# A change to a kernel

A Trainium2 kernel in raw Bass. Each change is traced through the code before it is run; then its result is given, and at the end why.

## The inputs

From the reference program:

~~~python
D_MODEL = 1024
BATCH = 1
SEQ = 512
DEPTH = 1
HEAD_DIM = 64
NSA_HEADS = 6
NSA_KV_HEADS = 2
NSA_GROUP = NSA_HEADS // NSA_KV_HEADS
CMP_BLOCK = 32
CMP_STRIDE = 16
CMP_HIDDEN = 256
SLC_BLOCK = 64
SLC_TOPN = 8
WIN = 512
NSA_QB = 64
FORCE_SCORE = 1e9
DIL_PAIRS = ((128, 1), (512, 4), (2048, 16))
DIL_HPG = 2
DIL_HEADS = DIL_HPG * len(DIL_PAIRS)
DIL_QB = 128
HG_HEADS = 4
HG_DIM = 64
HG_CHUNK = 64
LB_TINY = 1e-30
D_FF = 4 * D_MODEL
PLE_DIM = 256
EPS = 1e-6
NEG = -1e30
NSA_Q_W = NSA_HEADS * HEAD_DIM
NSA_KV_W = NSA_KV_HEADS * HEAD_DIM
DIL_W = DIL_HEADS * HEAD_DIM
HG_W = HG_HEADS * HG_DIM
IN_WIDTHS = (NSA_Q_W,) + (NSA_KV_W,) * 6 + (3 * NSA_HEADS,) + (DIL_W,) * 3 + (HG_W,) * 4
IN_TOTAL = sum(IN_WIDTHS)
MIX_W = NSA_Q_W + DIL_W + HG_W
kernel_name = 'hybrid_nsa_dilated_hgrn2_parallel'
_drawn_inputs = setup_inputs
def setup_inputs(seed: int = 0) -> dict:
    key = jax.random.key(seed)
    ks = jax.random.split(key, 18)
    f32 = jnp.float32
    def nrm(k, shape, fan_in):
        return jax.random.normal(k, shape, f32) * (fan_in ** -0.5)
    def gain(k, shape):
        return 1.0 + 0.05 * jax.random.normal(k, shape, f32)
    return {
        'x': jax.random.normal(ks[0], (BATCH, SEQ, D_MODEL), f32),
        'p': jax.random.normal(ks[1], (DEPTH, BATCH, SEQ, PLE_DIM), f32),
        'w_in': nrm(ks[2], (DEPTH, D_MODEL, IN_TOTAL), D_MODEL),
        'w_out': nrm(ks[3], (DEPTH, MIX_W, D_MODEL), MIX_W),
        'cmp_pos': 0.02 * jax.random.normal(ks[4], (DEPTH, 2, CMP_BLOCK, HEAD_DIM), f32),
        'cmp_w1': nrm(ks[5], (DEPTH, 2, CMP_BLOCK * HEAD_DIM, CMP_HIDDEN), CMP_BLOCK * HEAD_DIM),
        'cmp_w2': nrm(ks[6], (DEPTH, 2, CMP_HIDDEN, HEAD_DIM), CMP_HIDDEN),
        'hg_lb': 0.1 * jax.random.normal(ks[7], (DEPTH, HG_W), f32),
        'g_pre_mix': gain(ks[8], (DEPTH, D_MODEL)),
        'g_post_mix': gain(ks[9], (DEPTH, D_MODEL)),
        'g_pre_mlp': gain(ks[10], (DEPTH, D_MODEL)),
        'g_post_mlp': gain(ks[11], (DEPTH, D_MODEL)),
        'w_up': nrm(ks[12], (DEPTH, D_MODEL, D_FF), D_MODEL),
        'w_down': nrm(ks[13], (DEPTH, D_FF, D_MODEL), D_FF),
        'g_ple': gain(ks[14], (DEPTH, D_MODEL)),
        'w_ple_gate': nrm(ks[15], (DEPTH, D_MODEL, D_MODEL), D_MODEL),
        'w_ple_proj': nrm(ks[16], (DEPTH, PLE_DIM, D_MODEL), PLE_DIM),
    }
def setup_inputs(seed=0):
    import zlib
    import numpy as np
    out = dict(_drawn_inputs(seed))
    spreads = {}
    factors = {'cmp_pos': 6.727, 'g_ple': 23.925}
    for name, (base, spread) in spreads.items():
        noise = np.random.default_rng([zlib.crc32(name.encode()), seed]).standard_normal(out[name].shape)
        drawn = base * np.exp(spread * noise) if base else spread * noise
        out[name] = jnp.asarray(drawn.astype(out[name].dtype))
    for name, factor in factors.items():
        out[name] = (out[name] * factor).astype(out[name].dtype)
    return out
~~~

## The kernel

This version passes the check below. Parts that the changes do not touch are left out, as marked.

~~~python
import concourse.bass as bass
from concourse import mybir
from contextlib import ExitStack
import numpy as np
P = 128
SEQ, DM, DFF, PLE = 512, 1024, 4096, 256
TT = SEQ // P
KT = DM // P
HD = 64
NH, NKV, NG = 6, 2, 3
CB, CS, NC, NCP = 32, 16, 31, 32
DIL = 4
HGH = 4
MIX_ORDER = (0, 1, 2, 6, 7, 3, 4, 5)
PAN = 2048
EPS = 1e-6
NEG = -1e30
X_SPLIT = -40.0
LOG_TINY = float(np.log(1e-30))
N_IN = 18
G_PT = N_IN
G_PLE = G_PT + 1
G_OUT = G_PLE + 1
G_MLP = G_OUT + 4
EIGHTHS = 8
G_GATE = G_MLP + 4 * EIGHTHS
N_PANELS = G_GATE + 4
C_NQ, C_KC, C_KS, C_VS, C_KW, C_VW, C_GT = 0, 384, 640, 768, 896, 1024, 1152
C_DQ, C_DK, C_DV, C_HQ, C_HF, C_HI, C_HG = 1170, 1554, 1938, 2322, 2578, 2834, 3090
# ... lines 30 to 32 left out
TB_NSA = TB_D12 + 2 * 256
TB_CMP = TB_NSA + NH * SEQ
TB_RST = TB_CMP + NKV * TT * NG * NCP
TB_W = TB_RST + SEQ
LEVELS = (2, 4, 8, 16, 32, 64, 128)
HGC = 64
def slopes():
    n = 12
    s = (2.0 ** (-8.0 * np.arange(1, n + 1) / n)).reshape(-1, 4)
    return s[:, 2:].reshape(-1).astype(np.float32), s[:, :2].reshape(-1).astype(np.float32)
# ... lines 43 to 68 left out
def level_masks():
    s, q = np.arange(P)[:, None], np.arange(P)[None, :]
    m = [(s // L == q // L) & (q // (L // 2) == s // (L // 2) + 1) for L in LEVELS]
    return np.stack(m, 1).astype(np.int32)
def build(nc, xn, wst, gpre, gvec, gpost, pos, w2, ctab, lmask, eye, out):
    fp32, f32r, i32 = mybir.dt.float32, mybir.dt.float32r, mybir.dt.int32
    ALU, ACT, AX = mybir.AluOpType, mybir.ActivationFunctionType, mybir.AxisListType
    ctx = ExitStack()
    with ctx:
        def sb(name, shape, dt):
            return ctx.enter_context(nc.sbuf_tensor(name, shape, dt))
        def sem(name):
            return ctx.enter_context(nc.semaphore(name))
        raw = sb("raw", [P, 2, PAN], fp32)
        Whi = sb("Whi", [P, 2, PAN], f32r)
        Wlo = sb("Wlo", [P, 2, PAN], f32r)
# ... lines 85 to 88 left out
        AW = 26500
        arena = sb("arena", [P, AW], fp32)
        PB = [ctx.enter_context(nc.psum_tensor(f"bank{i}", [P, 512], fp32)) for i in range(8)]
        at = [0]
        def take(n):
            a = at[0]
            at[0] += n
            assert at[0] <= AW, at[0]
            return a
        def view(a, n):
            return arena[:, a:a + n]
        tab = view(take(TB_W), TB_W)
        aT = take(11 * SEQ)
        T = view(aT, 11 * SEQ).rearrange("p (j t) -> p j t", t=SEQ)
        Q0, KS, KW, DQ0, DK0 = 0, 3, 4, 5, 8
        V = view(take(5 * SEQ), 5 * SEQ).rearrange("p (v j e) -> p v j e", v=5, e=P)
        VS, VW, DV0 = 0, 1, 2
        HG = view(take(1024), 1024).rearrange("p (i c) -> p i c", i=TT)
# ... lines 107 to 112 left out
        CHN = view(take(512), 512).rearrange("p (b j) -> p b j", b=2)
        HQ = view(aX, 1024).rearrange("p (j t) -> p j t", j=2)
        HF = view(aX + 1024, 1024).rearrange("p (j t) -> p j t", j=2)
        HI = view(aX + 2048, 1024).rearrange("p (i c) -> p i c", i=TT)
        tA, tB, tC, tD = (view(aX + 3072 + 1024 * n, 1024) for n in range(4))
        AD = view(aX + 7168, 2048).rearrange("p (h i t) -> p h i t", h=HGH, i=TT)
        AO = view(aT + DQ0 * SEQ, 3072).rearrange("p (h b t) -> p h b t", h=HGH, t=P)
        PT = view(aX, 8192).rearrange("p (a b j t) -> p a b j t", a=2, b=2, j=TT)
        SR = view(aX + 8192, 4 * SEQ).rearrange("p (a n) -> p a n", a=4)
        PC = view(aX, 768)
        PCT = HG.rearrange("p i c -> p (i c)").rearrange("p (k t) -> p k t", k=NKV)
        DPT = view(aX, 2 * 768).rearrange("p (a b t) -> p a b t", a=2, t=P)
        DSR = view(aX + 1536, 3 * 768).rearrange("p (a n) -> p a n", a=3)
        XN = view(aX, 4096).rearrange("p (i n) -> p i n", i=TT)
# ... lines 127 to 129 left out
        KCV = view(aC, 1024).rearrange("p (b t) -> p b t", b=2)
        KD = view(aC + 1024, 1024).rearrange("p (b a u) -> p b a u", b=2, a=2)
        CT = view(aC, 1984).rearrange("p (b m k n) -> p b m k n", b=2, m=16, k=NKV)
        CA = view(aC + 2048, 1024).rearrange("p (b k u) -> p b k u", b=2, k=NKV)
        GS = view(aC, 1024)
        CHS = view(aC + 1024, 512)
        CHa = take(2 * 2 * 62)
        CH = view(CHa, 248).rearrange("p (b j n) -> p b j n", b=2, j=2)
        PR = view(TB_NSA, 4096).rearrange("p (i n) -> p i n", i=TT)
        assert TB_NSA + 4096 <= TB_W
        at[0] = TB_W
        H = view(take(4096), 4096).rearrange("p (i n) -> p i n", i=TT)
        Y = view(take(4096), 4096).rearrange("p (i n) -> p i n", i=TT)
        GB = view(take(2048), 2048).rearrange("p (a n) -> p a n", a=2)
# ... lines 144 to 170 left out
        raw_in = [sem("raw_in0"), sem("raw_in1")]
# ... lines 172 to 180 left out
        hi_done = sem("hi_done")
        lo_done = sem("lo_done")
# ... lines 183 to 208 left out
        hg_ev = sem("hg_ev")
# ... lines 210 to 223 left out
        cs_ev = sem("cs_ev")
        cs_exp = sem("cs_exp")
        cs_p = sem("cs_p")
        ct_mm = sem("ct_mm")
        ct_ev = sem("ct_ev")
        s_mm = sem("s_mm")
        s_ev = sem("s_ev")
        p_exp = sem("p_exp")
        p_done = sem("p_done")
        t_mm = sem("t_mm")
        t_ev = sem("t_ev")
        pv_done = sem("pv_done")
        ds_mm = sem("ds_mm")
        ds_ev = sem("ds_ev")
        dp_exp = sem("dp_exp")
        dp_done = sem("dp_done")
        dt_mm = sem("dt_mm")
        dt_ev = sem("dt_ev")
        dpv_done = sem("dpv_done")
        y_mm = sem("y_mm")
        y_ev = sem("y_ev")
        eps_set = sem("eps_set")
        y_sq = sem("y_sq")
        y_first = sem("y_first")
        y_gain = sem("y_gain")
# ... lines 249 to 270 left out
        def t_job(g, c, dst, scale=1.0):
            jobs.append((g, "T", c, P, None, dst, scale))
        def b_job(g, w, t, parts):
            jobs.append((g, "B", 0, w, t, parts, 1.0))
# ... lines 275 to 292 left out
        t_job(13, P, dv[0])
        t_job(14, 0, dv[1])
        for g in range(2):
            jobs.append((15, "X", 0, P, g, V[:, DV0 + 1 + g], 1.0))
        for j in range(2):
            t_job(15, j * P, T[:, DQ0 + j, :], -HD ** -0.5)
        t_job(16, 0, T[:, DQ0 + 2, :], -HD ** -0.5)
        t_job(16, P, T[:, DK0, :])
        for j in range(2):
            t_job(17, j * P, T[:, DK0 + 1 + j, :])
        panel_jobs = {g: [n for n, j in enumerate(jobs) if j[0] == g] for g in range(N_IN)}
        jobs_by = [sum(1 for j in jobs if j[0] <= g) for g in range(N_IN)]
        LEVEL_AT = {0: 4, 1: 6, 2: 8, 3: 9, 4: 10, 5: 11, 6: 12, 7: 13, 8: 14, 9: 15}
        steps = [("norm0",), ("scale0",), ("split", 1)]
        for g in range(N_IN):
            steps.append(("gemm", g))
            here = [lev for lev in LEVEL_AT if LEVEL_AT[lev] == g]
            if here:
                steps.append(("level_mm", here[0]))
            if g == 10:
                steps.append(("gates",))
            if g == 11:
                steps.append(("cmp_mlp",))
            if g == 15:
                steps.append(("hg_values",))
            if g == 16:
                steps.append(("cmp_scores",))
            if g == 3:
                steps.append(("cmp_im2col",))
            if g + 2 < G_PLE:
                steps.append(("split", g + 2))
            if g == 1:
                steps.append(("decay",))
            if g == 2:
# ... lines 327 to 330 left out
        PAIRS = (3, 5, 7, 9)
        def last_use(g):
            if g in PAIRS:
                return half_done, PAIRS.index(g) + 1
            if g < N_IN:
                return job_done, jobs_by[g]
            if g < G_OUT:
                return y_mm, 8
            if g < G_MLP:
                c = g - G_OUT
                return (half_done, 5 + c // 2) if c % 2 == 0 else (y_mm, 8 + 2 * c + 2)
            if g < G_GATE:
                q = g - G_MLP
                e, c = q // 4, q % 4
                return (up_mm, 4 * e + 2 * c + 2) if c < 2 else (dn_mm, 8 * e + 4 * (c - 2) + 4)
            c = g - G_GATE
            return (half_done, 7 + c // 2) if c % 2 == 0 else (gt_mm, 2 * c + 2)
        NLEV = 10
        HGB = (4, 5, 6, 7)
        rows = [(h, b, i) for h in range(NH) for b in range(2) for i in range(TT)]
        ROWB, TRB, OB = (0, 1, 2), (3, 4, 5), (6, 7)
        drows = [(r, hh) for r in range(DIL) for hh in range(2)]
        block = ctx.enter_context(nc.Block())
        @block.sync
        def _(sp):
            def load_panel(g):
                if g >= 2:
                    sp.wait_ge(lo_done, g - 1)
                sp.dma_start(raw[:, g % 2, :], wst[g]).then_inc(raw_in[g % 2], 16)
            for t in range(TT):
                sp.dma_start(XN[:, t, :], xn[t * P:(t + 1) * P, :]).then_inc(x_in[t], 16)
# ... lines 362 to 366 left out
            for g in range(2, G_OUT + 2):
                load_panel(g)
                if g == 5:
                    sp.wait_ge(kd_done, 1)
                    for b in range(2):
                        for par in range(2):
                            for k in range(NKV):
                                sp.dma_start(CA[par * HD:(par + 1) * HD, b, k, :],
                                             KD[k * HD:(k + 1) * HD, b, par, :]).then_inc(cmp_in, 16)
            sp.wait_ge(dpv_done, len(drows))
            sp.wait_ge(mix_lo, KT)
            sp.dma_start(H, xn.rearrange("(i p) n -> p i n", p=P)).then_inc(res_in, 16)
# ... lines 379 to 382 left out
            with sp.Fori(0, EIGHTHS // 2) as i:
                for c in range(8):
                    sp.wait_ge(lo_done, G_MLP + 2 + c - 1 + i * 8)
                    sp.dma_start(raw[:, (G_MLP + c) % 2, :],
                                 wst[bass.ds(G_MLP + 2 + c + i * 8, 1), :, :].rearrange("o p n -> (o p) n")
                                 ).then_inc(raw_in[(G_MLP + c) % 2], 16)
            for g in range(G_GATE + 2, N_PANELS):
                load_panel(g)
# ... lines 391 to 397 left out
        def _(pool):
            nc.gpsimd.memset(eps, EPS).then_inc(eps_set, 1)
            pool.dma_start(gvec_s[:, :, :], gvec).then_inc(small_in, 16)
            pool.dma_start(pos_s[:, :, :], pos).then_inc(small_in, 16)
            pool.dma_start(w2s, w2).then_inc(small_in, 16)
            pool.wait_ge(raw_in[0], 16)
            pool.dma_start(tab, ctab).then_inc(tab_in, 16)
            for u in (Uhi, Ulo):
                nc.gpsimd.memset(u[:, 3, 448:512].bitcast(fp32), 0.0).then_inc(z_done, 1)
            nc.gpsimd.memset(kcT, 0.0).then_inc(z_done, 1)
            nc.gpsimd.memset(vcR, 0.0).then_inc(z_done, 1)
            pool.wait_ge(job_evac, jobs_by[2])
            nc.gpsimd.tensor_copy(KD, KCV.rearrange("p b (u a) -> p b a u", a=2)).then_inc(kd_done, 1)
            pool.wait_ge(hg_k, 1)
            nc.gpsimd.memset(boff, 0.0).then_inc(off_seq, 1)
            done = 1
            bl = blk.rearrange("p (j c) -> p j c", j=2)
            for m, half in enumerate((1, 2, 4)):
                bo = boff[:, m * 16:(m + 1) * 16].rearrange("p (j c) -> p j c", j=2)
                for c0 in range(0, 8, 2 * half):
                    todo = [(c, bl[:, :, c], None if c == c0 + half - 1 else bo[:, :, c + 1])
                            for c in range(c0 + half - 1, c0 - 1, -1)]
                    todo += [(c, bl[:, :, c - 1], bo[:, :, c - 1]) for c in range(c0 + half + 1, c0 + 2 * half)]
                    for c, own, before in todo:
                        pool.wait_ge(off_seq, done)
                        if before is None:
                            nc.gpsimd.tensor_copy(bo[:, :, c], own).then_inc(off_seq, 1)
                        else:
                            nc.gpsimd.tensor_tensor(bo[:, :, c], own, before, ALU.add).then_inc(off_seq, 1)
                        done += 1
            pool.wait_ge(off_seq, done)
            nc.gpsimd.memset(warm, 0.0).then_inc(off_done, 1)
            pool.wait_ge(h_done, TT)
            nc.gpsimd.memset(Y, 0.0).then_inc(dn_ev, 1)
            for t in range(TT):
                pool.wait_ge(y_sq, 12 + t + 1)
                yv = Y[:, t, 512:1024]
                nc.gpsimd.tensor_tensor(yv, yv, GB[:, 1, 512:1024], ALU.mult).then_inc(y_gain2, 1)
        @block.scalar
        def _(act):
            seq = [0]
            def link(ins):
                seq[0] += 1
                ins.then_inc(act_seq, 1)
                act.wait_ge(act_seq, seq[0])
            def hi(g, count=None):
                act.wait_ge(raw_in[g % 2], 16 * (g // 2 + 1) if count is None else count)
                if count is None and g >= 2:
                    act.wait_ge(*last_use(g - 2))
                nc.scalar.activation(Whi[:, g % 2, :], raw[:, g % 2, :], ACT.Copy).then_inc(hi_done, 1)
            for step in steps:
                if step[0] == "norm0":
# ... lines 450 to 461 left out
                elif step[0] == "scale0":
                    act.wait_ge(gain_in, 16)
                    act.wait_ge(raw_in[0], 16)
                    for m in range(2):
                        nc.scalar.activation(Whi[:, 0, m * 1024:(m + 1) * 1024], raw[:, 0, m * 1024:(m + 1) * 1024],
                                             ACT.Copy).then_inc((w_hi, hi_done)[m], 1)
                        for k in range(4 * m, 4 * m + 4):
                            act.wait_ge(x_turned, k + 1)
# ... lines 470 to 473 left out
                elif step[0] == "gemm":
                    for n in panel_jobs[step[1]]:
# ... lines 476 to 480 left out
                        if kind == "B":
                            for a, (c, cw, part) in enumerate(dst):
# ... lines 483 to 485 left out
                                ins = nc.scalar.activation(part, piece, ACT.Copy)
                            ins.then_inc(job_evac, 1)
                            continue
                        if kind == "H":
                            src = src[0:2 * NC, 0:256]
                        elif kind == "X":
                            src = src.rearrange("p (r e) -> p r e", e=P)
                        nc.scalar.activation(dst, src, ACT.Copy, scale=scale).then_inc(job_evac, 1)
                elif step[0] == "decay":
                    act.wait_ge(hx, 1)
# ... lines 496 to 504 left out
                elif step[0] == "level_start":
                    for lev in (1, 2):
                        act.wait_ge(arg_done, lev)
                        nc.scalar.activation(tA, tA, ACT.Exp).then_inc(dec_done, 1)
                elif step[0] == "level" and step[1] < 9:
                    act.wait_ge(arg_done, step[1] + 1)
                    nc.scalar.activation(tA, tA, ACT.Exp).then_inc(dec_done, 1)
                elif step[0] == "cmp_im2col":
                    act.wait_ge(ct_done, 1)
                    nc.scalar.activation(Uhi[:, :, :].rearrange("p a t -> p (a t)")[:, 0:1984],
                                         view(aC, 1984), ACT.Copy).then_inc(ct_hi, 1)
                elif step[0] == "gates":
                    act.wait_ge(job_evac, jobs_by[10])
# ... lines 518 to 521 left out
                elif step[0] == "cmp_mlp":
                    act.wait_ge(chT_mm, 1)
                    nc.scalar.activation(view(CHa, 248), PB[7][:, 0:248], ACT.Copy).then_inc(chT_ev, 1)
                elif step[0] == "hg_values":
                    for a in range(2):
                        act.wait_ge(hgo_mm, a + 1)
                        nc.scalar.activation(tA[:, a * 512:(a + 1) * 512], PB[HGB[a]][:, :], ACT.Copy).then_inc(hgo_ev, 1)
                    act.wait_ge(hx, 4)
                    nc.scalar.activation(hgs, hgs, ACT.Sqrt).then_inc(hy, 1)
                elif step[0] == "hg_mix":
                    for j in range(2):
                        act.wait_ge(mixT_mm, j + 1)
                        nc.scalar.activation(Xhi[:, 6 + j, :], PB[HGB[2 + j]][:, :], ACT.Copy).then_inc(mix_hi, 1)
                elif step[0] == "cmp_scores":
                    act.wait_ge(cs_ev, 1)
                    nc.scalar.activation(PC, PC, ACT.Exp, scale=-1.0).then_inc(cs_exp, 1)
                elif step[0] == "cmp_turn":
                    for k in range(NKV):
                        act.wait_ge(ct_mm, k + 1)
                        nc.scalar.activation(PCT[0:96, k, :], PB[4 + k][0:96, :], ACT.Copy).then_inc(ct_ev, 1)
                elif step[0] == "nsa":
                    def t_copy(n):
                        h, b, i = rows[n]
                        act.wait_ge(t_mm, n + 1)
                        if i == 0 and b == 0 and h >= 2:
                            act.wait_ge(pv_done, h - 1)
                        nc.scalar.activation(PT[:, h % 2, b, 0:i + 1, i * P:(i + 1) * P],
                                             PB[TRB[n % 3]][:, 0:(i + 1) * P].rearrange("p (j t) -> p j t", t=P),
                                             ACT.Copy).then_inc(t_ev, 1)
                    def mix_evac(j):
                        act.wait_ge(pv_done, 2 * j + 2)
                        nc.scalar.activation(Xhi[:, j, :], PB[OB[j % 2]][:, :], ACT.Copy).then_inc(mix_hi, 1)
                    for n in range(len(rows) + 3):
                        if n < len(rows):
                            w = (rows[n][2] + 1) * P
                            act.wait_ge(s_ev, n + 1)
                            nc.scalar.activation(SR[:, n % 4, 0:w], SR[:, n % 4, 0:w], ACT.Exp,
                                                 bias=mneg[:, n:n + 1], scale=-1.0,
                                                 accum_out=den[:, n:n + 1]).then_inc(p_exp, 1)
                        if 3 <= n < len(rows) + 3:
                            t_copy(n - 3)
                        if n == 24:
                            hi(G_PLE)
                        if n >= 27 and (n - 27) % 16 == 0:
                            mix_evac((n - 27) // 16)
                elif step[0] == "dil":
                    def dt_copy(n):
                        if n >= 2:
                            act.wait_ge(dpv_done, n - 1)
                        act.wait_ge(dt_mm, n + 1)
                        nc.scalar.activation(DPT[:, n % 2, 0:4, :], PB[3][:, :].rearrange("p (j t) -> p j t", t=P),
                                             ACT.Copy).then_inc(dt_ev, 1)
                        nc.scalar.activation(DPT[:, n % 2, 4:6, :], PB[4][:, 0:256].rearrange("p (j t) -> p j t", t=P),
                                             ACT.Copy).then_inc(dt_ev, 1)
                    for n in range(len(drows) + 2):
                        if n < len(drows):
# ... lines 578 to 585 left out
                        if n >= len(drows):
                            hi(G_OUT + n - len(drows))
                    act.wait_ge(dpv_done, len(drows))
                    for g in range(3):
                        nc.scalar.activation(Xhi[:, 3 + g, :].rearrange("p (i r) -> p i r", r=DIL),
                                             PB[5 + g][:, :].rearrange("p (r i) -> p i r", r=DIL),
                                             ACT.Copy).then_inc(mix_hi, 1)
            def y_half(a, nh, t):
                if a == 0:
                    act.wait_ge(y_mm, 8 + 4 * nh + t + 1)
                    return PB[4 * nh + t][:, :]
                act.wait_ge(dn_ev, 1 + 8 * (EIGHTHS - 1) + 4 * nh + t + 1)
                return Y[:, t, nh * 512:(nh + 1) * 512]
            def first_halves(a):
                for t in range(TT):
                    src = y_half(a, 0, t)
                    if a:
                        act.wait_ge(y_sq, 4 + t + 1)
                    nc.scalar.activation(squares[:, t % 2, :], src, ACT.Square,
                                         accum_out=ss_a[:, 4 * a + t:4 * a + t + 1]).then_inc(y_sq, 1)
                    act.wait_ge(y_sq, 8 * a + t + 1)
# ... lines 607 to 637 left out
            def mlp_turn(i, last):
                for e in range(2):
                    for c in range(4):
                        if c < 2:
                            for f in range(2 * c, 2 * c + 2):
# ... lines 643 to 646 left out
                                act.wait_ge(up_sq, i * 8 + u + 1)
                                nc.scalar.activation(Uhi[:, f, :], usq[:, f % 2, :], ACT.Copy).then_inc(up_hi, 1)
                        if last and e == 1 and c == 3:
                            continue
# ... lines 651 to 673 left out
        def _(dve):
            seq = [0]
            def link(ins):
                seq[0] += 1
                ins.then_inc(dve_seq, 1)
                dve.wait_ge(dve_seq, seq[0])
            def lo(g, count=None):
                dve.wait_ge(hi_done, g + 1 if count is None else count)
                nc.vector.tensor_tensor(Wlo[:, g % 2, :], raw[:, g % 2, :], Whi[:, g % 2, :].bitcast(fp32),
                                        ALU.subtract).then_inc(lo_done, 1)
            V2 = nc.vector
            def level_args(lev):
# ... lines 686 to 688 left out
                if lev <= 6:
                    L = LEVELS[lev - 1]
# ... lines 691 to 708 left out
            def level_products(lev):
                dve.wait_ge(dec_done, lev)
                if lev > 1:
                    dve.wait_ge(hg_mm, 4 * lev)
                link(V2.tensor_tensor(tC, HQ.rearrange("p j t -> p (j t)"), tA, ALU.mult))
                V2.tensor_tensor(tD, HF.rearrange("p j t -> p (j t)"), tA, ALU.mult).then_inc(qk_done, 1)
            for step in steps:
# ... lines 716 to 764 left out
                elif step[0] == "level_mm":
                    lev = step[1]
                    for h in range(HGH):
# ... lines 768 to 774 left out
                        elif lev <= 7:
                            dve.wait_ge(hg_ev, 4 * (lev - 1) + h + 1)
                            V2.copy_predicated(AD[:, h], masks[:, lev - 1, :].unsqueeze(1).broadcast_to([P, TT, P]),
                                               pb3).then_inc(hg_ev, 1)
                        elif lev == 8:
                            V2.tensor_copy(AO[:, h, 0:2, :], pb3[:, 0:2, :]).then_inc(hg_ev, 1)
                        else:
                            V2.tensor_copy(AO[:, h, 2:6, :], pb3).then_inc(hg_ev, 1)
                elif step[0] == "cmp_im2col":
                    dve.wait_ge(cmp_in, 8 * 16)
                    last = None
                    for b in range(2):
                        for k in range(NKV):
                            for mh in range(2):
# ... lines 789 to 791 left out
                                if b == 1 and k == 1 and mh == 1:
                                    ins.then_inc(ct_done, 1)
                    dve.wait_ge(ct_hi, 1)
                    dve.wait_ge(ct_done, 1)
                    V2.tensor_tensor(Ulo[:, :, :].rearrange("p a t -> p (a t)")[:, 0:1984], view(aC, 1984),
                                     Uhi[:, :, :].rearrange("p a t -> p (a t)")[:, 0:1984].bitcast(fp32),
                                     ALU.subtract).then_inc(ct_lo, 1)
                elif step[0] == "gates":
                    chn, hg = CHN[0:2 * NC, :, :].rearrange("p b j -> p (b j)"), HG.rearrange("p i c -> p (i c)")
# ... lines 801 to 822 left out
                elif step[0] == "hg_mix":
                    for j in range(2):
                        dve.wait_ge(mix_hi, j + 1)
                        V2.tensor_tensor(Xlo[:, 6 + j, :], PB[HGB[2 + j]][:, :], Xhi[:, 6 + j, :].bitcast(fp32),
                                         ALU.subtract).then_inc(mix_lo, 1)
                elif step[0] == "cmp_scores":
                    dve.wait_ge(gate_sig, 3)
# ... lines 830 to 834 left out
                    link(V2.tensor_scalar(cst, cst, 1e25, None, ALU.min))
                    V2.tensor_tensor(pc3, pc3, cst.unsqueeze(2).broadcast_to([P, 24, NCP]), ALU.subtract).then_inc(cs_ev, 1)
                    dve.wait_ge(cs_exp, 1)
                    link(V2.tensor_reduce(csum, pc3, AX.X, ALU.add))
# ... lines 839 to 845 left out
                elif step[0] == "nsa":
                    gv = gates.rearrange("p (i h b) -> p i h b", h=NH, b=3)
                    def normalise(n):
                        h, b, i = rows[n]
                        w = (i + 1) * P
                        dve.wait_ge(p_exp, n + 1)
                        link(V2.reciprocal(rden[:, n:n + 1], den[:, n:n + 1]))
                        V2.tensor_scalar(SR[:, n % 4, 0:w], SR[:, n % 4, 0:w], rden[:, n:n + 1],
                                         gv[:, i, h, 1 + b:2 + b], ALU.mult, ALU.mult).then_inc(p_done, 1)
                    def mix_lo_part(j):
                        dve.wait_ge(mix_hi, 2 + j + 1)
                        V2.tensor_tensor(Xlo[:, j, :], PB[OB[j % 2]][:, :], Xhi[:, j, :].bitcast(fp32),
                                         ALU.subtract).then_inc(mix_lo, 1)
                    for n in range(len(rows) + 3):
                        if n < len(rows):
                            h, b, i = rows[n]
                            w = (i + 1) * P
                            dve.wait_ge(s_mm, n + 1)
                            if n >= 4:
                                dve.wait_ge(t_mm, n - 3)
                            V2.tensor_tensor_reduce(out=SR[:, n % 4, 0:w], in0=ntab[:, h, SEQ - w:SEQ],
                                                    in1=PB[ROWB[n % 3]][:, 0:w], scale=1.0, scalar=3e38,
                                                    op0=ALU.add, op1=ALU.min,
                                                    accum_out=mneg[:, n:n + 1]).then_inc(s_ev, 1)
                        if 1 <= n < len(rows) + 1:
                            normalise(n - 1)
                        if n == 25:
                            lo(G_PLE)
                        if n >= 27 and (n - 27) % 16 == 0:
                            mix_lo_part((n - 27) // 16)
                elif step[0] == "dil":
                    def normalise(n):
                        dve.wait_ge(dp_exp, n + 1)
                        link(V2.reciprocal(rden[:, 48 + n:49 + n], den[:, 48 + n:49 + n]))
                        V2.tensor_scalar(DSR[:, n % 3, :], DSR[:, n % 3, :], rden[:, 48 + n:49 + n], None,
                                         ALU.mult).then_inc(dp_done, 1)
                    for n in range(len(drows) + 1):
                        if n < len(drows):
                            r, hh = drows[n]
                            dve.wait_ge(ds_mm, n + 1)
                            if n >= 3:
                                dve.wait_ge(dt_mm, n - 2)
                            link(V2.tensor_tensor_reduce(out=DSR[:, n % 3, 0:SEQ], in0=d0tab[:, hh, 3 - r:3 - r + SEQ],
                                                         in1=PB[0][:, :],
                                                         scale=1.0, scalar=3e38, op0=ALU.add, op1=ALU.min,
                                                         accum_out=st[:, 32 + n:33 + n]))
                            link(V2.tensor_tensor_reduce(out=DSR[:, n % 3, SEQ:768], in0=d12tab[:, hh, :],
                                                         in1=PB[1][:, 0:256],
                                                         scale=1.0, scalar=3e38, op0=ALU.add, op1=ALU.min,
                                                         accum_out=st[:, 40 + n:41 + n]))
                            V2.tensor_tensor(mneg[:, 48 + n:49 + n], st[:, 32 + n:33 + n], st[:, 40 + n:41 + n],
                                             ALU.min).then_inc(ds_ev, 1)
                        if n >= 1:
                            normalise(n - 1)
                        if n == 1:
                            mix_lo_part(2)
                        if n < len(drows):
                            dve.wait_ge(y_mm, n + 1)
                            V2.tensor_copy(PR[:, n % TT, (n // TT) * 512:(n // TT + 1) * 512], PB[2][:, :]).then_inc(y_ev, 1)
                    lo(G_OUT)
                    lo(G_OUT + 1)
                    for g in range(3):
                        dve.wait_ge(mix_hi, 5 + g + 1)
                        V2.tensor_tensor(Xlo[:, 3 + g, :].rearrange("p (i r) -> p i r", r=DIL),
                                         PB[5 + g][:, :].rearrange("p (r i) -> p i r", r=DIL),
                                         Xhi[:, 3 + g, :].bitcast(fp32).rearrange("p (i r) -> p i r", r=DIL),
                                         ALU.subtract).then_inc(mix_lo, 1)
            def first_halves(a):
                if a == 0:
                    dve.wait_ge(res_in, 48)
                for t in range(TT):
                    dve.wait_ge(y_sq, 8 * a + t + 1)
                    V2.tensor_tensor(Y[:, t, 0:512], PB[t][:, :] if a == 0 else Y[:, t, 0:512], GB[:, a, 0:512],
                                     ALU.mult).then_inc(y_gain, 1)
                V2.tensor_scalar(bias_a[:, TT * a:TT * a + TT], ss_a[:, TT * a:TT * a + TT], 1.0 / DM, EPS,
                                 ALU.mult, ALU.add).then_inc(y_first, 1)
            def last_add(t):
                yv = Y[:, t, 512:1024]
                dve.wait_ge(dn_mm, 8 * EIGHTHS - 4 + t + 1)
                dve.wait_ge(dn_ev, 8 * (EIGHTHS - 1) + 1)
                V2.tensor_tensor(yv, yv, PB[4 + t][:, :], ALU.add).then_inc(dn_ev, 1)
            def post_norm(a):
# ... lines 928 to 949 left out
                for k in range(KT):
                    dve.wait_ge(x_hi, KT * a + k + 1)
                    V2.scalar_tensor_tensor(out=Xlo[:, k, :], in0=PB[k][:, :], scalar=gvec_s[:, a, k:k + 1],
                                            in1=Xhi[:, k, :].bitcast(fp32), op0=ALU.mult,
                                            op1=ALU.subtract).then_inc(x_lo, 1)
            for g in range(G_OUT + 2, G_OUT + 4):
                lo(g)
# ... lines 957 to 960 left out
            def mlp_turn(i, last):
                for e in range(2):
                    for c in range(4):
                        if c < 2:
                            for f in range(2 * c, 2 * c + 2):
# ... lines 966 to 973 left out
                                V2.tensor_tensor(Ulo[:, f, :], usq[:, f % 2, :], Uhi[:, f, :].bitcast(fp32),
                                                 ALU.subtract).then_inc(up_lo, 1)
                        elif not (last and e == 1 and c == 3):
                            nh = c - 2
# ... lines 978 to 1003 left out
        def _(pe):
            mm = nc.tensor.matmul
            def three(out_ap, w, x, start, stop):
                mm(out_ap, w[0], x[0], start=start, stop=False)
                mm(out_ap, w[0], x[1], start=False, stop=False)
                return mm(out_ap, w[1], x[0], start=False, stop=stop)
            def W(g, a, b):
                return Whi[:, g % 2, a:b], Wlo[:, g % 2, a:b]
            def X(k, sl):
                return Xhi[:, k, sl], Xlo[:, k, sl]
            def d_scores(n):
                r, hh = drows[n]
                if n == 0:
                    pe.wait_ge(s_ev, len(rows))
                else:
                    pe.wait_ge(ds_ev, n)
                p = slice(hh * HD, (hh + 1) * HD)
                mm(PB[0][:, :], T[p, DQ0, r:SEQ:DIL], T[p, DK0, :], start=True, stop=True)
                for g in range(1, 3):
                    last = mm(PB[1][:, (g - 1) * P:g * P],
                              T[p, DQ0 + g, r:SEQ:DIL], T[p, DK0 + g, r:SEQ:DIL], start=True, stop=True)
                last.then_inc(ds_mm, 1)
            for step in steps:
# ... lines 1027 to 1034 left out
                elif step[0] == "gemm":
                    g = step[1]
                    if g:
                        pe.wait_ge(lo_done, g + 1)
                    mine = panel_jobs[g]
                    second = g - 1 in PAIRS
                    if g in PAIRS or second:
                        mine = panel_jobs[g if second else g + 1]
                    if g == 0:
                        for k in range(KT):
                            pe.wait_ge(hn_lo, max(k + 1, 2))
                            if k % 4 == 0:
                                pe.wait_ge(*((w_lo, 1) if k == 0 else (lo_done, 1)))
                            for n in mine:
                                c = jobs[n][2]
# ... lines 1050 to 1086 left out
                elif step[0] == "level_mm":
                    lev = step[1]
                    if lev == 0:
                        pe.wait_ge(hg_k, 1)
                        Qs, Ks = HQ, HF
                    else:
                        pe.wait_ge(qk_done, lev)
                        Qs = tC.rearrange("p (j t) -> p j t", j=2)
                        Ks = tD.rearrange("p (j t) -> p j t", j=2)
                    for h in range(HGH):
                        j, r = h // 2, slice((h % 2) * HD, (h % 2 + 1) * HD)
                        bank = PB[HGB[h]]
                        if lev:
                            pe.wait_ge(hg_ev, 4 * (lev - 1) + h + 1)
                        if lev == 6:
                            pe.wait_ge(c2_ev, 4)
                        if lev <= 7:
                            for i in range(TT):
                                last = mm(bank[:, i * P:(i + 1) * P], Ks[r, j, i * P:(i + 1) * P], Qs[r, j, i * P:(i + 1) * P],
                                          start=True, stop=True)
                        elif lev == 8:
                            for b, s in enumerate((0, 2)):
                                last = mm(bank[:, b * P:(b + 1) * P], Ks[r, j, s * P:(s + 1) * P],
                                          Qs[r, j, (s + 1) * P:(s + 2) * P], start=True, stop=True)
                        else:
                            for s in range(2):
                                last = mm(bank[:, s * 256:(s + 1) * 256], Ks[r, j, s * P:(s + 1) * P], Qs[r, j, 256:512],
                                          start=True, stop=True)
                        last.then_inc(hg_mm, 1)
                elif step[0] == "cmp_mlp":
                    pe.wait_ge(ch_done, 1)
                    pe.wait_ge(small_in, 48)
                    pe.wait_ge(eye_in, 16)
                    pe.wait_ge(hg_ev, 4 * 6)
                    for b in range(2):
                        for j in range(2):
                            last = nc.tensor.transpose(PB[7][:, (2 * b + j) * 62:(2 * b + j + 1) * 62],
                                                       CHN[0:2 * NC, b, j * P:(j + 1) * P], ident[0:2 * NC, 0:2 * NC])
                    last.then_inc(chT_mm, 1)
                    pe.wait_ge(chT_ev, 1)
                    for k in range(NKV):
                        for j in range(2):
                            mm(PB[4][k * HD:(k + 1) * HD, 0:NC], w2s[:, 0, j, :], CH[:, 0, j, k * NC:(k + 1) * NC],
                               start=(j == 0), stop=(j == 1))
                    for g in range(NG):
                        for k in range(NKV):
# ... lines 1133 to 1136 left out
                elif step[0] == "hg_values":
                    pe.wait_ge(hg_ev, 4 * NLEV)
                    pe.wait_ge(job_evac, jobs_by[4])
                    OFF = {(0, 1): 0, (2, 3): 1, (0, 2): 2, (0, 3): 3, (1, 2): 4, (1, 3): 5}
# ... lines 1141 to 1175 left out
                elif step[0] == "nsa":
                    def transposes(n):
                        h, b, i = rows[n]
                        pe.wait_ge(p_done, n + 1)
                        if n in (1, 2):
                            pe.wait_ge(ct_ev, n)
                        if n >= 3:
                            pe.wait_ge(t_ev, n - 2)
                        for j in range(i + 1):
                            last = nc.tensor.transpose(PB[TRB[n % 3]][:, j * P:(j + 1) * P],
                                                       SR[:, n % 4, j * P:(j + 1) * P], ident)
                        last.then_inc(t_mm, 1)
                    PIECES = [[None], [(0, 0)], [(0, 1)], [(0, 2), (0, 3)], [(1, 0)], [(1, 1)], [(1, 2), (1, 3)]]
                    def values(h, piece):
                        k, g, half = h // NG, h % NG, h % 2
                        j2 = h // 2
                        if piece == 0:
                            pe.wait_ge(t_ev, 8 * h + 8)
                            pe.wait_ge(mix_lo, 2)
                            if half == 0 and j2 >= 2:
                                pe.wait_ge(mix_lo, 2 + j2 - 1)
                        o = PB[OB[j2 % 2]][half * HD:(half + 1) * HD, :]
                        for what in PIECES[piece]:
                            if what is None:
                                mm(o, vcR[32 * g:32 * g + NCP, k, :], PCT[32 * g:32 * g + NCP, k, :], start=True, stop=False)
                                continue
                            b, s = what
                            last = mm(o[:, s * P:SEQ], V[:, (VS, VW)[b], s, k * HD:(k + 1) * HD],
                                      PT[:, h % 2, b, s, s * P:SEQ], start=False, stop=(b == 1 and s == TT - 1))
                        if piece == len(PIECES) - 1:
                            last.then_inc(pv_done, 1)
                    for n in range(len(rows) + 11):
                        if n < len(rows):
                            h, b, i = rows[n]
                            k, g = h // NG, h % NG
                            if n < 3:
                                pe.wait_ge(job_evac, len(jobs) - 2 + n)
                            else:
                                pe.wait_ge(s_ev, n - 2)
# ... lines 1215 to 1223 left out
                elif step[0] == "dil":
                    def product(n):
                        t, c = n % TT, (n // TT) * 512
                        pe.wait_ge(lo_done, G_PLE + 1)
                        if n:
                            pe.wait_ge(y_ev, n)
                        for k in range(2):
                            last = three(PB[2][:, :], W(G_PT, k * SEQ + t * P, k * SEQ + (t + 1) * P),
                                         W(G_PLE, k * DM + c, k * DM + c + 512), k == 0, k == 1)
                        last.then_inc(y_mm, 1)
                    def transposes(n):
                        pe.wait_ge(dp_done, n + 1)
                        if n == 0:
                            pe.wait_ge(t_ev, len(rows))
                        if n >= 1:
                            pe.wait_ge(dt_ev, 2 * n)
                        for j in range(6):
                            bank = PB[3 + j // 4]
                            last = nc.tensor.transpose(bank[:, (j % 4) * P:(j % 4 + 1) * P],
                                                       DSR[:, n % 3, j * P:(j + 1) * P], ident)
                        last.then_inc(dt_mm, 1)
                    def values(n):
                        r, hh = drows[n]
                        pe.wait_ge(dt_ev, 2 * n + 2)
                        if n == 0:
                            pe.wait_ge(mix_lo, 5)
                        c = slice(hh * HD, (hh + 1) * HD)
                        for s in range(TT):
                            mm(PB[5][c, r * P:(r + 1) * P], V[:, DV0, s, c], DPT[:, n % 2, s, :], start=(s == 0), stop=(s == TT - 1))
                        for g in range(1, 3):
                            last = mm(PB[5 + g][c, r * P:(r + 1) * P], V[:, DV0 + g, r, c], DPT[:, n % 2, 3 + g, :],
                                      start=True, stop=True)
                        last.then_inc(dpv_done, 1)
                    for n in range(len(drows) + 3):
                        if n < len(drows):
                            if n:
                                d_scores(n)
                            product(n)
                        if 2 <= n < len(drows) + 2:
                            transposes(n - 2)
                        if n >= 3:
                            values(n - 3)
            pe.wait_ge(y_ev, 8)
            for c in range(4):
                g = G_OUT + c
                nh, kh = c // 2, c % 2
                pe.wait_ge(mix_lo, KT if kh else 5)
                pe.wait_ge(lo_done, g + 1)
                for t in range(TT):
                    for k in range(4):
                        last = three(PB[4 * nh + t][:, :], X(MIX_ORDER[4 * kh + k], slice(t * P, (t + 1) * P)),
                                     W(g, k * 512, (k + 1) * 512), kh == 0 and k == 0, kh == 1 and k == 3)
                    if kh == 1:
                        last.then_inc(y_mm, 1)
                if kh == 0:
                    last.then_inc(half_done, 1)
            def turn_h(a):
                pe.wait_ge(y_gain, 8 * a + 4)
                for t in range(TT):
                    if a == 0:
                        pe.wait_ge(diag_done, t + 1)
                    else:
# ... lines 1286 to 1296 left out
            with pe.Fori(0, EIGHTHS // 2) as i:
                for e in range(2):
                    up0 = 0 if e == 0 else 4
                    for c in range(2):
                        g = G_MLP + 4 * e + c
                        pe.wait_ge(lo_done, i * 8 + g + 1)
                        for f in range(2 * c, 2 * c + 2):
                            if e == 1:
# ... lines 1305 to 1311 left out
                    for nh in range(2):
                        g = G_MLP + 4 * e + 2 + nh
                        b0 = 4 if (nh == 0) == (e == 0) else 0
                        pe.wait_ge(lo_done, i * 8 + g + 1)
                        if nh == 1:
                            pe.wait_ge(up_lo, i * 8 + 4 * e + 4)
# ... lines 1318 to 1331 left out
            for c in range(4):
                g = G_GATE + c
                nh, kh = c // 2, c % 2
                pe.wait_ge(lo_done, g + 1)
                for t in range(TT):
                    for k in range(4):
# ... lines 1338 to 1347 left out
    def cols(g, parts):
        v = out[g].reshape(P, KT, 256)
        o = 0
        for c, n in parts:
            v[:, :, o:o + n] = w_in[:, c:c + n].reshape(KT, P, n).transpose(1, 0, 2)
            o += n
    def block(g, w):
        out[g] = w.reshape(4, P, 512).transpose(1, 0, 2).reshape(P, PAN)
# ... lines 1356 to 1358 left out
    def pair(g, parts):
        o = 0
        for c, n in parts:
            for m in range(2):
                out[g + m].reshape(P, 4, 512)[:, :, o:o + n] = \
                    w_in[m * 512:(m + 1) * 512, c:c + n].reshape(4, P, n).transpose(1, 0, 2)
            o += n
# ... lines 1366 to 1391 left out
def kernel(**inputs):
# ... lines 1393 to 1414 left out
    for name in arrays:
        arrays[name] = _np.ascontiguousarray(arrays[name])
        args.append(nc.dram_tensor(name, arrays[name].shape, _mybir.dt.from_np(arrays[name].dtype),
                                   kind="ExternalInput").ap())
    args.append(nc.dram_tensor("out", (SEQ, DM), _mybir.dt.float32, kind="ExternalOutput").ap())
# ... lines 1420 to 1423 left out
~~~

## The check

Each version is built for the chip and then run in the instruction-level simulator with its race detector on. The run must end, and the outputs must be finite and agree with the reference within bounds. A version can fail by a data race, a semaphore race, a deadlock, NaN or inf, wrong values, a read of memory that it has not written, or a refusal by the build. The simulator fills memory that was never written with NaN and refuses most reads of bytes that still belong to an earlier tile.

## Change 1, to the kernel above

~~~diff
--- before.py
+++ after.py
@@ -233,6 +233,7 @@
         t_mm = sem("t_mm")
         t_ev = sem("t_ev")
         pv_done = sem("pv_done")
+        ple_hi = sem("ple_hi")
         ds_mm = sem("ds_mm")
         ds_ev = sem("ds_ev")
         dp_exp = sem("dp_exp")
@@ -302,7 +303,7 @@
             t_job(17, j * P, T[:, DK0 + 1 + j, :])
         panel_jobs = {g: [n for n, j in enumerate(jobs) if j[0] == g] for g in range(N_IN)}
         jobs_by = [sum(1 for j in jobs if j[0] <= g) for g in range(N_IN)]
-        LEVEL_AT = {0: 4, 1: 6, 2: 8, 3: 9, 4: 10, 5: 11, 6: 12, 7: 13, 8: 14, 9: 15}
+        LEVEL_AT = {0: 4, 1: 6, 2: 7, 3: 8, 4: 10, 5: 11, 6: 12, 7: 13, 8: 14, 9: 15}
         steps = [("norm0",), ("scale0",), ("split", 1)]
         for g in range(N_IN):
             steps.append(("gemm", g))
@@ -311,7 +312,7 @@
                 steps.append(("level_mm", here[0]))
             if g == 10:
                 steps.append(("gates",))
-            if g == 11:
+            if g == 12:
                 steps.append(("cmp_mlp",))
             if g == 15:
                 steps.append(("hg_values",))
@@ -427,6 +428,9 @@
                         done += 1
             pool.wait_ge(off_seq, done)
             nc.gpsimd.memset(warm, 0.0).then_inc(off_done, 1)
+            pool.wait_ge(ple_hi, 4)
+            nc.gpsimd.tensor_tensor(Wlo[:, G_PLE % 2, :], raw[:, G_PLE % 2, :], Whi[:, G_PLE % 2, :].bitcast(fp32),
+                                    ALU.subtract).then_inc(lo_done, 1)
             pool.wait_ge(h_done, TT)
             nc.gpsimd.memset(Y, 0.0).then_inc(dn_ev, 1)
             for t in range(TT):
@@ -561,7 +565,11 @@
                         if 3 <= n < len(rows) + 3:
                             t_copy(n - 3)
                         if n == 24:
-                            hi(G_PLE)
+                            act.wait_ge(raw_in[G_PLE % 2], 16 * (G_PLE // 2 + 1))
+                            act.wait_ge(*last_use(G_PLE - 2))
+                        if 24 <= n < 28:
+                            q = slice((n - 24) * 512, (n - 23) * 512)
+                            nc.scalar.activation(Whi[:, G_PLE % 2, q], raw[:, G_PLE % 2, q], ACT.Copy).then_inc(ple_hi, 1)
                         if n >= 27 and (n - 27) % 16 == 0:
                             mix_evac((n - 27) // 16)
                 elif step[0] == "dil":
@@ -869,8 +877,6 @@
                                                     accum_out=mneg[:, n:n + 1]).then_inc(s_ev, 1)
                         if 1 <= n < len(rows) + 1:
                             normalise(n - 1)
-                        if n == 25:
-                            lo(G_PLE)
                         if n >= 27 and (n - 27) % 16 == 0:
                             mix_lo_part((n - 27) // 16)
                 elif step[0] == "dil":
@@ -897,11 +903,11 @@
                                              ALU.min).then_inc(ds_ev, 1)
                         if n >= 1:
                             normalise(n - 1)
-                        if n == 1:
-                            mix_lo_part(2)
-                        if n < len(drows):
-                            dve.wait_ge(y_mm, n + 1)
-                            V2.tensor_copy(PR[:, n % TT, (n // TT) * 512:(n // TT + 1) * 512], PB[2][:, :]).then_inc(y_ev, 1)
+                            if n == 1:
+                                mix_lo_part(2)
+                            m = n - 1
+                            dve.wait_ge(y_mm, m + 1)
+                            V2.tensor_copy(PR[:, m % TT, (m // TT) * 512:(m // TT + 1) * 512], PB[2][:, :]).then_inc(y_ev, 1)
                     lo(G_OUT)
                     lo(G_OUT + 1)
                     for g in range(3):
@@ -1098,7 +1104,7 @@
                         bank = PB[HGB[h]]
                         if lev:
                             pe.wait_ge(hg_ev, 4 * (lev - 1) + h + 1)
-                        if lev == 6:
+                        if lev == 7:
                             pe.wait_ge(c2_ev, 4)
                         if lev <= 7:
                             for i in range(TT):
@@ -1117,7 +1123,7 @@
                     pe.wait_ge(ch_done, 1)
                     pe.wait_ge(small_in, 48)
                     pe.wait_ge(eye_in, 16)
-                    pe.wait_ge(hg_ev, 4 * 6)
+                    pe.wait_ge(hg_ev, 4 * 7)
                     for b in range(2):
                         for j in range(2):
                             last = nc.tensor.transpose(PB[7][:, (2 * b + j) * 62:(2 * b + j + 1) * 62],
@@ -1258,18 +1264,20 @@
                         if n < len(drows):
                             if n:
                                 d_scores(n)
-                            product(n)
+                        if 1 <= n <= len(drows):
+                            product(n - 1)
+                        if n >= 3:
+                            values(n - 3)
                         if 2 <= n < len(drows) + 2:
                             transposes(n - 2)
-                        if n >= 3:
-                            values(n - 3)
-            pe.wait_ge(y_ev, 8)
             for c in range(4):
                 g = G_OUT + c
                 nh, kh = c // 2, c % 2
                 pe.wait_ge(mix_lo, KT if kh else 5)
                 pe.wait_ge(lo_done, g + 1)
                 for t in range(TT):
+                    if c == 0 and t == 2:
+                        pe.wait_ge(y_ev, 8)
                     for k in range(4):
                         last = three(PB[4 * nh + t][:, :], X(MIX_ORDER[4 * kh + k], slice(t * P, (t + 1) * P)),
                                      W(g, k * 512, (k + 1) * 512), kh == 0 and k == 0, kh == 1 and k == 3)
~~~

### Trace

1. The diff, hunk by hunk.
 - A semaphore `ple_hi` is added.
 - `LEVEL_AT` moves level 2 from panel 8 to 7, and level 3 from 9 to 8.
 - The `cmp_mlp` step moves from after g == 11 to after g == 12.
 - Pool gets a subtract over `raw`, `Whi` and `Wlo` slot `G_PLE % 2`, which increments `lo_done`.
 - Scalar: `hi(G_PLE)` becomes two waits at n = 24 and four quarter copies at n = 24..27, each incrementing `ple_hi`.
 - Vector: `lo(G_PLE)` at n == 25 is removed.
 - Vector, dilated loop: the `PB[2]` copy to `PR` is delayed by one trip.
 - Tensor: the `c2_ev` wait moves from level 6 to 7, and cmp_mlp's `hg_ev` wait goes from 24 to 28.
 - Tensor, dilated loop: `product` is delayed by one trip and `values` comes before `transposes`. The `y_ev` 8 wait moves inside c == 0, t == 2.

2. Levels and cmp_mlp. At g = 12 the step list is gemm 12, `level_mm` 6, then `cmp_mlp`. Its wait `hg_ev >= 28` needs levels 0 to 6 evacuated, four increments each, which the DVE does in its own `level_mm` 6. Does level 7 then overwrite cmp_mlp's banks? Level 7 waits `c2_ev >= 4` before its matmuls, and level 6 precedes cmp_mlp on the PE. The two constants moved together. Level 2 now falls between the halves of pair 7/8; level 3 formerly sat at 9, also between the halves of a pair. The gemm bank choice and `level_args` are partly left out, so nothing more is concluded there.

3. The Pool subtract. `N_IN` = 18, so `G_PT` = 18, `G_PLE` = 19, `G_OUT` = 20; slot 1. All operands are SBUF, which Pool may access. It waits `ple_hi >= 4`, so all four quarters of `Whi` exist, and the copies follow `raw_in[1]` and `last_use(17)`, which frees the slot. Can its `lo_done` increment overtake the DVE's for panel 18? The copy at n = 24 follows `s_ev >= 25`, which the DVE issues after panel 18's subtract; the Trainium skill states that VectorE's queue is strict FIFO. Pool therefore takes `lo_done` from 19 to 20. The reload of raw slot 1 is panel 21, which waits `lo_done >= 20`. This access is ordered.

4. Dilated loop on the PE. n = 0: nothing new. n = 1: `d_scores(1)` waits `ds_ev` 1, then `product(0)`. n = 2: `d_scores(2)`, `product(1)` waiting `y_ev` 1, `transposes(0)` waiting `dp_done` 1. The DVE at n = 1 does scores 1, `normalise(0)`, then waits `y_mm` 1 and gives `y_ev` 1, so nothing is circular. n = 3: `values(0)` waits `dt_ev` 2, from the copy of transposes(0) at PE n = 2. n = 8: `product(7)` waits `y_ev` 7, given at DVE n = 7; then `values(5)`, `transposes(6)`. DVE n = 8 copies m = 7, giving `y_ev` 8. No cycle appears in this loop.

5. The y gemm's banks. c == 0 writes `PB[0]` and `PB[1]` before the moved `y_ev` wait. Their last DVE reads are scores 7, before `ds_ev` 8, and `transposes(7)` waits `dp_done` 8, which the DVE issues later. `PB[2]` sits behind `y_ev` 8, and `PB[3]` is behind `values(7)`'s `dt_ev` 16. These are closed.

6. The waits and increments that went with the removed calls. The old `hi(G_PLE)` ended in `.then_inc(hi_done, 1)`. The four new copies increment only `ple_hi`. Does anything else replace that `hi_done` increment? Pool increments `lo_done` only, and no other hunk names `hi_done`.

 The consumer's line is unchanged:
 `dve.wait_ge(hi_done, g + 1 if count is None else count)`.
 It expects one increment per panel, 0 to g. Panel 0 gives one through `(w_hi, hi_done)[m]`, and the splits cover 1 to 18, because `g + 2 < G_PLE` ends at 18. The count entering nsa is 19, and the old code's panel 19 made it 20.

7. Counting onwards. After the dilated rows, scalar n = 8 runs `hi(20)`: `hi_done` = 20. n = 9 runs `hi(21)`: `hi_done` = 21. `hi(20)` waits `last_use(18)` = (`y_mm`, 8), reached after product(7). `hi(21)` waits `last_use(19)`, also `y_mm` 8.
 On the DVE, `lo(G_OUT)` waits `hi_done >= 21`: satisfied late, after `hi(21)`, and `lo_done` becomes 21. `lo(G_OUT + 1)` waits `hi_done >= 22`. Only the split of panel 22 can supply that.

8. Can panel 22 be split while the DVE sits there? `hi(22)` waits `raw_in[0] >= 16 * 12`, that is, the load of panel 22. SP's loop `for g in range(2, G_OUT + 2)` ends at panel 21. After it come `sp.wait_ge(dpv_done, len(drows))` and `sp.wait_ge(mix_lo, KT)`, and panel 22 can be loaded only after those; the left-out lines 379 to 382 lie behind them too.
 `mix_lo` counts 2 from hg_mix, 2 from nsa (n = 27 and 43) and 1 from `mix_lo_part(2)`: 5. The remaining three are the `Xlo[:, 3 + g, :]` subtracts, which stand after `lo(G_OUT + 1)` on the DVE. So `mix_lo` stays at 5 and SP never passes 8.

9. Could another engine break this? The PE may run c = 0, since `mix_lo >= 5` and `lo_done >= 21` hold, and gives `half_done` 5, but at c = 1 it waits `mix_lo >= 8`. Scalar can copy the three Xhi groups, but panel 22's data never arrives. Pool waits `h_done`, whose producer is left out, and its printed work touches no `hi_done`. The circle is closed: DVE on `hi_done` 22, scalar on panel 22's `raw_in`, SP on `mix_lo` 8, `mix_lo` on the DVE.

10. Weighing. The Pool split, the reordered dilated loop and the moved `y_ev` wait all trace clean on the printed lines; level placement depends partly on lines left out. The lost `hi_done` increment blocks on every schedule, with no branch that avoids it. The forecast is a hang at `lo(G_OUT + 1)`.

Verdict before the run: it deadlocks (chance of passing: 3 in 100).

### Result

The version deadlocked.

~~~text
DeadlockException: Deadlock detected!
simulate(): machine quiescent with 16 timeline(s) still parked — deadlock:
  core 0 I-111: parked on SemWait { wait: SyncWait { sync_type: semaphore, id: 148, ant_name: Some("mix_lo"), wait_mode: sem_ge_imm, wait_value: Some(8), wait_reg: None }, receive_overhead_ns: 0 }
  core 0 I-1901: parked on SemWait { wait: SyncWait { sync_type: semaphore, id: 114, ant_name: Some("hi_done"), wait_mode: sem_ge_imm, wait_value: Some(22), wait_reg: None }, receive_overhead_ns: 7 }
  core 0 I-273: parked on SemWait { wait: SyncWait { sync_type: semaphore, id: 185, ant_name: Some("h_done"), wait_mode: sem_ge_imm, wait_value: Some(4), wait_reg: None }, receive_overhead_ns: 35 }
[cut]
~~~

## Trying a fix

Step 6 found it. The message's `hi_done` wait for 22 is `lo(G_OUT + 1)`, one increment short; its `mix_lo` 8 is step 8's circle. The message is cut. This repair counts panel 19 once, after its last quarter copy, while Pool still awaits all four.

~~~diff
--- before.py
+++ after.py
@@ -429,5 +429,6 @@
             pool.wait_ge(off_seq, done)
             nc.gpsimd.memset(warm, 0.0).then_inc(off_done, 1)
-            pool.wait_ge(ple_hi, 4)
+            pool.wait_ge(ple_hi, 3)
+            pool.wait_ge(hi_done, G_PLE + 1)
             nc.gpsimd.tensor_tensor(Wlo[:, G_PLE % 2, :], raw[:, G_PLE % 2, :], Whi[:, G_PLE % 2, :].bitcast(fp32),
                                     ALU.subtract).then_inc(lo_done, 1)
@@ -570,5 +571,6 @@
                         if 24 <= n < 28:
                             q = slice((n - 24) * 512, (n - 23) * 512)
-                            nc.scalar.activation(Whi[:, G_PLE % 2, q], raw[:, G_PLE % 2, q], ACT.Copy).then_inc(ple_hi, 1)
+                            nc.scalar.activation(Whi[:, G_PLE % 2, q], raw[:, G_PLE % 2, q],
+                                                 ACT.Copy).then_inc(hi_done if n == 27 else ple_hi, 1)
                         if n >= 27 and (n - 27) % 16 == 0:
                             mix_evac((n - 27) // 16)
~~~

The fourth quarter now takes `hi_done` from 19 to 20, so `hi(20)` and `hi(21)` supply 21 and 22. Pool waits for three quarters on `ple_hi` and the fourth on `hi_done`. The next `hi_done` increment follows `y_mm` 8, hence Pool's subtract, so the new wait is not blurred. The main risk is a fault hidden behind the hang, in the y gemm or in left-out lines around the moved levels; the printed orderings make that less likely than a pass. Chance of passing: 86 in 100.

The patched version passed the check.

The run confirms that one `hi_done` increment for panel 19 was missing; the patched version was not run on a chip. The patch cures the fault and keeps the quarter copies, Pool's subtract and the other hunks. Pool still starts after the fourth quarter, and `ple_hi` 3 adds nothing where ScalarE completes in order. No run tested the level moves or the reordered dilated loop alone.

## Why change 1 failed

The deciding rule comes from the code: a semaphore used as a running count needs every increment that its later waits count, whichever engine does the work in between. `lo` waits `hi_done, g + 1`, so `hi_done` must rise once for each panel. Before the change, the `.then_inc(hi_done, 1)` inside `hi(G_PLE)` did that for panel 19. A chip would hang too: the semaphore waits are the program's own (not run).

The trace in hindsight. The forecast was right. Steps 6 to 8 decided it and hold: the lost increment, the count one short, and SP held behind `mix_lo`. The message shows only the values waited for; the counts reached come from the code. Recounted: panels 0 to 18 give 19, and panels 20 and 21 give 21; `mix_lo` is 2 + 2 + 1. The patched version keeps the reordered dilated loop, the moved `y_ev` wait, the level moves and the Pool subtract, so its pass settles those doubts together, and for the simulator only. Step 2 left the level placement open because the gemm banks and `level_args` are partly left out; step 9's remark on Pool rested on an unseen producer of `h_done`.

To carry over. When a helper call is unrolled or moved to another engine under a new semaphore, list every increment the helper made and recount each later wait that uses the old semaphore as a running count.
